# A change to a kernel

A Trainium2 kernel in raw Bass. Each change is traced through the code before it is run; then its result is given, and at the end why.

## The inputs

From the reference program:

~~~python
D_MODEL = 1024
BATCH = 1
SEQ = 1024
DEPTH = 2
N_MIXERS = 2
ROPE_THETA = 500000.0
NORM_EPS = 1e-6
Q_BLOCK = 128
MLA_HEADS = 16
MLA_Q_LORA = 384
MLA_KV_LORA = 256
MLA_NOPE = 64
MLA_ROPE = 32
MLA_V = 64
MLA_QK = MLA_NOPE + MLA_ROPE
MLA_DOWN = MLA_Q_LORA + MLA_KV_LORA + MLA_ROPE
DIFF_HEADS = 8
DIFF_HEAD_DIM = 64
DIFF_V = 2 * DIFF_HEAD_DIM
DIFF_ROPE = DIFF_HEAD_DIM // 4
DIFF_QK_WIDTH = DIFF_HEADS * 2 * DIFF_HEAD_DIM
DIFF_V_WIDTH = DIFF_HEADS * DIFF_V
DIFF_QKV = 2 * DIFF_QK_WIDTH + DIFF_V_WIDTH
D_FF = 2816
CONV_WIDTH = 3
N_MLA_LAYERS = (DEPTH + N_MIXERS - 1) // N_MIXERS
N_DIFF_LAYERS = DEPTH // N_MIXERS
kernel_name = 'hybrid_mla_diffattn_convffn_encoder'
_drawn_inputs = setup_inputs
def setup_inputs(seed: int = 0) -> dict:
    key = jax.random.key(seed)
    ks = jax.random.split(key, 24)
    f32 = jnp.float32
    def dense(k, lead, fan_in, fan_out):
        return jax.random.normal(k, lead + (fan_in, fan_out), f32) * fan_in ** -0.5
    def gain(k, shape):
        return 1.0 + 0.02 * jax.random.normal(k, shape, f32)
    na, nb = (N_MLA_LAYERS,), (N_DIFF_LAYERS,)
    return {
        'x': jax.random.normal(ks[0], (BATCH, SEQ, D_MODEL), f32),
        'positions': jnp.broadcast_to(jnp.arange(SEQ, dtype=jnp.int32), (BATCH, SEQ)),
        'attn_norm_g': gain(ks[1], (DEPTH, D_MODEL)),
        'ffn_norm_g': gain(ks[2], (DEPTH, D_MODEL)),
        'final_norm_g': gain(ks[3], (D_MODEL,)),
        'mla_w_down': dense(ks[4], na, D_MODEL, MLA_DOWN),
        'mla_q_norm_g': gain(ks[5], na + (MLA_Q_LORA,)),
        'mla_kv_norm_g': gain(ks[6], na + (MLA_KV_LORA,)),
        'mla_w_uq': dense(ks[7], na, MLA_Q_LORA, MLA_HEADS * MLA_QK),
        'mla_w_ukv': dense(ks[8], na, MLA_KV_LORA, MLA_HEADS * (MLA_NOPE + MLA_V)),
        'mla_w_o': dense(ks[9], na, MLA_HEADS * MLA_V, D_MODEL),
        'diff_w_qkv': dense(ks[10], nb, D_MODEL, DIFF_QKV),
        'diff_lam_q1': 0.1 * jax.random.normal(ks[11], nb + (DIFF_HEAD_DIM,), f32),
        'diff_lam_k1': 0.1 * jax.random.normal(ks[12], nb + (DIFF_HEAD_DIM,), f32),
        'diff_lam_q2': 0.1 * jax.random.normal(ks[13], nb + (DIFF_HEAD_DIM,), f32),
        'diff_lam_k2': 0.1 * jax.random.normal(ks[14], nb + (DIFF_HEAD_DIM,), f32),
        'diff_w_o': dense(ks[15], nb, DIFF_V_WIDTH, D_MODEL),
        'ffn_w_up': dense(ks[16], (DEPTH,), D_MODEL, 2 * D_FF),
        'ffn_conv_w': jax.random.normal(ks[17], (DEPTH, CONV_WIDTH, 2 * D_FF), f32) * CONV_WIDTH ** -0.5,
        'ffn_conv_b': 0.02 * jax.random.normal(ks[18], (DEPTH, 2 * D_FF), f32),
        'ffn_w_down': dense(ks[19], (DEPTH,), D_FF, D_MODEL),
    }
def setup_inputs(seed=0):
    import zlib
    import numpy as np
    out = dict(_drawn_inputs(seed))
    spreads = {}
    factors = {'final_norm_g': 26.928,
     'mla_q_norm_g': 8.0,
     'mla_kv_norm_g': 8.0,
     'diff_lam_k2': 146.992,
     'ffn_norm_g': 8.0,
     'diff_lam_q1': 14.074,
     'diff_lam_k1': 38.126,
     'diff_lam_q2': 25.392,
     'ffn_conv_b': 8.0,
     'diff_w_qkv': 3.197,
     'diff_w_o': 3.214}
    for name, (base, spread) in spreads.items():
        noise = np.random.default_rng([zlib.crc32(name.encode()), seed]).standard_normal(out[name].shape)
        drawn = base * np.exp(spread * noise) if base else spread * noise
        out[name] = __import__('jax').numpy.asarray(drawn.astype(out[name].dtype))
    for name, factor in factors.items():
        out[name] = (out[name] * factor).astype(out[name].dtype)
    return out
~~~

## The kernel

This version passes the check below. Parts that the changes do not touch are left out, as marked.

~~~python
import math
from contextlib import ExitStack
import numpy as np
import concourse.bass as bass
from concourse import mybir
F32 = mybir.dt.float32
F32R = mybir.dt.float32r
I32 = mybir.dt.int32
ACT = mybir.ActivationFunctionType
ALU = mybir.AluOpType
AX_X = mybir.AxisListType.X
P = 128
# ... lines 13 to 22 left out
CQ, CKV = MLA_Q_LORA // P, MLA_KV_LORA // P
# ... lines 24 to 32 left out
FT = D_FF // P
GROUPS = FT // 2
# ... lines 35 to 40 left out
KB = 1024
HX_AT = 28928
WEIGHTS_AT = HX_AT - 512 - 24 * KB
HX_HI_AT, HX_LO_AT = HX_AT, HX_AT + 56 * KB
X_IN_AT = HX_LO_AT + 56 * KB
RAW_AT = X_IN_AT + 32 * KB
SUMS_AT = RAW_AT + 8 * KB
LOCAL_HI_AT = SUMS_AT + 6 * KB
LOCAL_LO_AT = LOCAL_HI_AT + 6 * KB
PARTS_AT = LOCAL_LO_AT + 6 * KB
# ... lines 51 to 54 left out
LATENT_AT = 155392
# ... lines 56 to 72 left out
def need(eng, sem, count):
    if isinstance(count, int) and count <= 0:
        return
    eng.wait_ge(sem, count)
def flat(ap):
    return ap.rearrange("p a n -> p (a n)")
def by_half(buf, first=0):
    return lambda k, half: buf[:, first + k, half * HALF:(half + 1) * HALF]
class Norm:
    def __init__(self, sem, tag, n, width, stat, per_tile=False):
# ... lines 83 to 101 left out
        return sum(1 for q, _ in done if q % 2 == k % 2)
# ... lines 103 to 178 left out
    for i, (squares, half, ready, count) in enumerate(parts):
# ... lines 180 to 200 left out
        self.lo_done = sem("unscaled_lo")
# ... lines 202 to 231 left out
    def __init__(self, sem, tag, space, used=None, count=lambda n: n, total=0):
        self.raw, self.hi, self.lo = space
        self.total = total
        self.loaded, self.hi_done, self.lo_done = sem(tag + "_loaded"), sem(tag + "_hi_done"), sem(tag + "_lo_done")
        self.used, self.count = used or sem(tag + "_used"), count
def weight_space(sb, tag, tiles=KT):
    return [sb(tag + part, [P, tiles, P], dt) for part, dt in (("_raw", F32), ("_hi", F32R), ("_lo", F32R))]
class Ahead:
    def __init__(self, slots, sources):
        self.slots, self.sources = slots, sources
    def load(self, sp, old):
        for w, last, source in zip(self.slots, old, self.sources):
            if last:
                sp.wait_ge(last.hi_done, last.total)
                sp.wait_ge(last.lo_done, last.total)
            sp.dma_start(w.raw[:], source).then_inc(w.loaded, 16)
# ... lines 248 to 258 left out
def split_high(act, w, n, used=None):
# ... lines 260 to 262 left out
    act.activation(w.hi[:], w.raw[:], ACT.Copy).then_inc(w.hi_done, 1)
def split_low(pool, w, n):
    pool.wait_ge(w.hi_done, n + 1)
    pool.tensor_tensor(w.lo[:], w.raw[:], w.hi[:].bitcast(F32), ALU.subtract).then_inc(w.lo_done, 1)
def wait_weight(pe, w, n):
    pe.wait_ge(w.hi_done, n + 1)
    pe.wait_ge(w.lo_done, n + 1)
# ... lines 270 to 308 left out
        table, to, rows = tables[i]
# ... lines 310 to 315 left out
EARLY_SPLITS, EARLY_PRODUCTS = 5, 2
def project_phase(nc, tag, x, hh, hl, w_dram, cst, ones, attn_dram, outputs, x_dram, spill_dram, nm, out_norm, slots,
                  ahead, acc=None, early=None):
    with ExitStack() as c:
        def sb(name, shape, dt):
            return c.enter_context(nc.sbuf_tensor(tag + name, shape, dt))
        def sem(name):
            return nc.alloc_semaphore(name=tag + name)
# ... lines 324 to 329 left out
        if acc is None:
            acc = [c.enter_context(nc.psum_tensor(f"{tag}acc{s}", [P, SEQ], F32)) for s in range(2)]
# ... lines 332 to 338 left out
        total = c.enter_context(nc.psum_tensor(tag + "total", [P, SEQ], F32))
# ... lines 340 to 350 left out
        block = c.enter_context(nc.Block())
        @block.sync
        def _(sp):
# ... lines 354 to 356 left out
            sp.dma_start(slots[2].raw[:], w_dram[2]).then_inc(slots[2].loaded, 16)
# ... lines 358 to 370 left out
        def _(act):
            if normed:
                norm_act(act, nm)
            else:
                for k, half in own_splits:
                    cols = slice(half * HALF, (half + 1) * HALF)
                    act.activation(hh[:, k, cols], o_raw[:, k, cols], ACT.Copy).then_inc(o_hi, 1)
# ... lines 378 to 399 left out
        def _(pool):
# ... lines 401 to 407 left out
        def _(dve):
            if normed:
                norm_dve(dve, nm)
            else:
                for i, (k, half) in enumerate(own_splits):
                    cols = slice(half * HALF, (half + 1) * HALF)
                    dve.wait_ge(o_hi, i + 1)
                    dve.tensor_tensor(hl[:, k, cols], o_raw[:, k, cols], hh[:, k, cols].bitcast(F32),
                                      ALU.subtract).then_inc(o_lo, 1)
# ... lines 417 to 446 left out
        def _(pe):
# ... lines 448 to 450 left out
            def column(m, half, k):
                w, cols = slots[m % 3], slice(half * HALF, (half + 1) * HALF)
                high, low = early if early and half == 0 and k < EARLY_SPLITS else (hh, hl)
# ... lines 454 to 489 left out
        self.hi_done, self.lo_done, self.total, self.used, self.count = hi_done, lo_done, total, used, count
B11, B22, B21, T2, T1, T3, T4 = range(7)
B12 = T4
PAIRS = FT
HIGH_AT = {B11: 0, B21: 1, B22: 2, T3: 6, T2: 8, T1: 9, T4: 12}
LOW_AT = {B22: 3, B11: 4, B21: 5, T3: 7, T2: 10, T1: 11, T4: 13}
# ... lines 496 to 509 left out
class UpBlocks:
    def __init__(self, nc, layer, spaces):
        def at(name, shape, dt, offset):
            return nc.alloc_sbuf_tensor_at(f"up{layer}_{name}", shape, dt, offset=offset)
        def sem(name):
            return nc.alloc_semaphore(name=f"up{layer}_{name}")
        local_raw = at("raw", [P, 2, KT, P], F32, RAW_AT)
        self.raw = [[spaces[0][0][:], spaces[1][0][:]], [local_raw[:, 0], local_raw[:, 1]]]
        self.sums = at("sums", [P, 3, 4, P], F32, SUMS_AT)
# ... lines 519 to 521 left out
        first, second = slice(0, 4), slice(4, 8)
# ... lines 523 to 527 left out
        self.summed, self.hi_done, self.lo_done = sem("summed"), sem("block_hi"), sem("block_lo")
        self.plain = [WeightSlot(sem, "plain0", spaces[0]), WeightSlot(sem, "plain1", [spaces[1][0], *value])]
    def block_raw(self, par, name):
        first, second = slice(0, 4), slice(4, 8)
# ... lines 532 to 535 left out
def add_sums(pool, w, p, par, loaded):
    pool.wait_ge(w.raw_loaded[par], loaded)
    pool.tensor_tensor(w.block_raw(par, "S1"), w.block_raw(par, "A21"), w.block_raw(par, "A22"),
                       ALU.add).then_inc(w.summed, 1)
    pool.wait_ge(w.summed, 4 * p - 3)
    pool.tensor_tensor(w.block_raw(par, "S2"), w.block_raw(par, "S1"), w.block_raw(par, "A11"),
                       ALU.subtract).then_inc(w.summed, 1)
    pool.wait_ge(w.summed, 4 * p - 2)
    pool.tensor_tensor(w.block_raw(par, "S4"), w.block_raw(par, "A12"), w.block_raw(par, "S2"),
                       ALU.subtract).then_inc(w.summed, 1)
def block_high(act, w, p, par, name):
    act.activation(w.hi[name], w.block_raw(par, name), ACT.Copy).then_inc(w.hi_done, 1)
def block_low(pool, w, p, par, name):
    pool.wait_ge(w.hi_done, block_no(p, name))
    pool.tensor_tensor(w.lo[name], w.block_raw(par, name), w.hi[name].bitcast(F32),
                       ALU.subtract).then_inc(w.lo_done, 1)
class UpAhead:
    def __init__(self, blocks, up_dram):
        self.blocks, self.up_dram = blocks, up_dram
    def load(self, sp, old):
        for s in range(2):
            sp.wait_ge(old[s].hi_done, old[s].total)
            sp.wait_ge(old[s].lo_done, old[s].total)
            sp.dma_start(self.blocks.raw[0][s], self.up_dram[s]).then_inc(self.blocks.plain[s].loaded, 16)
        for s in range(2):
            sp.dma_start(self.blocks.raw[1][s], self.up_dram[2 + s]).then_inc(self.blocks.raw_loaded[1], 16)
    def split_high(self, act, old):
        split_high(act, self.blocks.plain[1], 0)
        act.wait_ge(self.blocks.summed, 3)
        for name in ("S4", "S2", "S1"):
            block_high(act, self.blocks, 1, 1, name)
        act.wait_ge(old[0].used, old[0].count(old[0].total))
# ... lines 568 to 572 left out
            block_low(pool, self.blocks, 1, 1, name)
        split_low(pool, self.blocks.plain[0], 0)
STEPS = ((0, 2), (4, 2), (8, 2), (12, 1), (14, 2), (18, 2))
SHORT = 3
ORDER = ("P1", "P2", "P3", "P6", "P5", "P7", "P4")
# ... lines 578 to 624 stand in the diff
    tag = f"ffn{layer}_"
    with ExitStack() as c:
        def at(name, shape, dt, offset):
            return nc.alloc_sbuf_tensor_at(tag + name, shape, dt, offset=offset)
        def sem(name):
            return nc.alloc_semaphore(name=tag + name)
        blocks_of_x = at("b", [P, 14, 4, HALF], F32R, HX_AT)
        b_hi = {t: blocks_of_x[:, place] for t, place in HIGH_AT.items()}
        b_lo = {t: blocks_of_x[:, place] for t, place in LOW_AT.items()}
        parts = at("parts", [P, 3, HALF], F32, PARTS_AT)
        s1, u2, v = [parts[:, i, :] for i in range(3)]
        conv = at("conv", [P, 2, SEQ], F32, CONV_AT)
        warm = at("warm", [P, 1], F32, WARM_AT)
# ... lines 638 to 646 left out
        ADDS, NACC = 2 * KT, 8
        down_a = at("down_raw", [P, 2, KT, P], F32, X_IN_AT + 24 * KB)
        down_a_hi, down_a_lo = [at("down" + part, [P, 2, KT, P], F32R, HX_AT + 8 * KB * place[B22])
                                for part, place in (("_hi", HIGH_AT), ("_lo", LOW_AT))]
        last_hi, last_lo = [at("last" + part, [P, 2, KT, P], F32R, HX_AT + 8 * KB * place[T4])
                            for part, place in (("_hi", HIGH_AT), ("_lo", LOW_AT))]
# ... lines 653 to 655 left out
        def down_parts(g, s):
            if isinstance(g, int) and g == GROUPS - 1:
                return [last_hi[:, 0], last_hi[:, 1]], [last_lo[:, 0], last_lo[:, 1]]
            return down_hi[s], down_lo[s]
        y_at = ((X_IN_AT, X_IN_AT + 8 * KB, X_IN_AT + 16 * KB),
                (LOCAL_HI_AT, HX_AT + 8 * KB * HIGH_AT[T3], HX_AT + 8 * KB * LOW_AT[T3]))
        y_raw, y_hi, y_lo = [[at(f"y_{part}{s}", [P, 2, SEQ], dt, y_at[s][i]) for s in range(2)]
                             for i, (part, dt) in enumerate((("raw", F32), ("hi", F32R), ("lo", F32R)))]
# ... lines 664 to 666 left out
        raw_loaded, summed, hi_done, lo_done = blocks.raw_loaded, blocks.summed, blocks.hi_done, blocks.lo_done
        raw, w_hi, w_lo, block_raw = blocks.raw, blocks.hi, blocks.lo, blocks.block_raw
# ... lines 669 to 673 left out
        silu_done, y_done, y_stored = sem("silu_done"), sem("y_done"), sem("y_stored")
        if prepared is None:
            y_loaded = [sem(f"y_loaded{s}") for s in range(2)]
            down_loaded = [sem(f"down_loaded{s}") for s in range(2)]
            d_hi, d_lo = sem("down_hi"), sem("down_lo")
# ... lines 679 to 685 stand in the diff
        if prepared is not None:
            tiles = [at(f"tiles{i}", [P, 4, SEQ], F32, (X_IN_AT, RAW_AT)[i]) for i in range(2)]
            y_block = [[at(f"y_block_{part}{i}", [P, 2, HALF], F32R, HX_AT + 8 * KB * place + 4 * KB * z)
                        for z, part in enumerate(("hi", "lo"))] for i, place in enumerate(PLACES)]
            slack = [at("weights_" + part, [P, KT, P], F32R, WARM_AT + 512 + 4 * KB * z) for z, part in enumerate(("hi", "lo"))]
            raw_too = [at(f"weights_raw{i}", [P, KT, P], F32R, WEIGHTS_AT + 12 * KB * i) for i in range(2)]
            weights = [[slack[0][:], slack[1][:]], [raw_too[0][:], raw_too[1][:]],
                       [spaces[0][1][:], spaces[0][2][:]], [spaces[1][1][:], spaces[1][2][:]]]
            short_at = HX_AT + 8 * KB * HIGH_AT[T2]
            short_raw, short_lo, short_hi = [at("short_" + n, [P, 2, UNIT, P], dt, to) for n, dt, to in
                                             (("raw", F32, short_at), ("lo", F32R, short_at), ("hi", F32R, SUMS_AT + 14 * KB))]
            sq_part = at("sq_part", [P, 8, HALF], F32, X_IN_AT)
            tiles_loaded = [sem(f"tiles_loaded{i}") for i in range(2)]
            weights_loaded = [sem(f"weights_loaded{i}") for i in range(W_RING)]
            y_hi_done, y_lo_done, y_diff = sem("y_hi_done"), sem("y_lo_done"), sem("y_diff")
            short_loaded, short_summed, short_hi_done, short_lo_done = [
                sem("short_" + n) for n in ("loaded", "summed", "hi_done", "lo_done")]
        def ring(n):
            return n if n < 7 * SHORT else n - 7
        def quarter(s, name):
            size, buf = STEPS[s][1], tiles[s % 2]
            upper, lower = buf[:, 0:size, :], buf[:, size:2 * size, :]
            left, right = slice(0, HALF), slice(HALF, SEQ)
            return {B11: upper[:, :, left], T3: upper[:, :, left], T1: upper[:, :, right], B21: lower[:, :, left],
                    T4: lower[:, :, left], B22: lower[:, :, right], T2: lower[:, :, right]}[name]
        BLOCK = {"P1": B11, "P3": B22, "P2": B21, "P6": T2, "P5": T1, "P7": T3, "P4": T4}
# ... lines 712 to 715 left out
        def block_hi(act, n):
# ... lines 717 to 724 left out
            act.activation(parts_of(n)[0], quarter(s, name), ACT.Copy).then_inc(y_hi_done, 1)
        def block_lo(pool, n):
            pool.wait_ge(y_hi_done, n + 1)
            hi, lo = parts_of(n)
            pool.tensor_tensor(lo, quarter(n // 7, BLOCK[ORDER[n % 7]]), hi.bitcast(F32), ALU.subtract).then_inc(y_lo_done, 1)
        def tiles_count(s):
            return 16 * sum(2 * size for i, (_, size) in enumerate(STEPS[:s + 1]) if i % 2 == s % 2)
        def difference(pool, s, name):
# ... lines 733 to 736 left out
            else:
                pool.wait_ge(y_diff, 4 * s + i)
                pool.wait_ge(y_lo_done, 7 * s + {T2: 3, T3: 1, T4: 2}[name])
            pool.tensor_tensor(quarter(s, name), quarter(s, minuend), quarter(s, subtrahend), ALU.subtract).then_inc(y_diff, 1)
# ... lines 741 to 762 left out
        if prepared is None:
            last_use = [LastUse(d_hi, d_lo, 4 * (GROUPS - 1), acc_ready, lambda n: ADDS * (GROUPS - 1)) for s in range(2)]
# ... lines 765 to 791 left out
        def t_part(buf, t, q):
            return buf[t][:, 2 * q:2 * q + 2, :]
        def cycles(eng, cycle):
            cycle(1, 1, 1)
            cycle(2, 0, 2)
            with eng.Fori(1, (PAIRS - 2) // 2) as i:
                cycle(2 * i + 1, 1, i + 1)
                cycle(2 * i + 2, 0, i + 2)
            cycle(PAIRS - 1, 1, PAIRS // 2)
# ... lines 801 to 809 stand in the diff
        def vec(base, s, pair):
            return vecs[:, bass.ds(pair + (base + FT * s), 1)]
        block = c.enter_context(nc.Block())
        @block.sync
        def _(sp):
            def load_raw(p, par):
                for s in range(2):
                    sp.dma_start(raw[par][s], up_dram[bass.ds(2 * p + s, 1)].rearrange("a p k m -> (a p) k m")) \
# ... lines 818 to 826 left out
            def load_tiles(s):
                first, size = STEPS[s]
                for j in range(2 * size):
                    sp.wait_ge(y_stored, 16 * (first + j + 1))
                    sp.dma_start(tiles[s % 2][:, j, :], y_dram[first + j]).then_inc(tiles_loaded[s % 2], 16)
            def load_weights(n):
                slot, at, first = ring(n) % W_RING, P * WEIGHT_AT[ORDER[n % 7]], 4 * (n // 7 - (n // 7 > SHORT))
                for z in range(2):
                    sp.dma_start(weights[slot][z].rearrange("p (u e) m -> p u (e m)", e=2).bitcast(F32),
                                 prepared[first:first + 4, z, :, at:at + 2 * P].rearrange("u p c -> p u c")) \
                      .then_inc(weights_loaded[slot], 16)
            def load_short():
                for u in range(2):
                    for r in range(2):
                        for a in range(2):
                            k, to = 4 * u + r, 4 * r + 2 * a
                            sp.dma_start(short_raw[:, u, to:to + 2, :], down_dram[STEPS[SHORT][0] + a, :, k:k + 3:2, :]) \
                              .then_inc(short_loaded, 16)
# ... lines 845 to 851 left out
            for s in range(2):
                sp.wait_ge(up[s].hi_done, 1)
                sp.wait_ge(up[s].lo_done, 1)
            load_raw(2, 0)
            def cycle(p, par, m):
# ... lines 857 to 867 left out
                elif not (isinstance(p, int) and p == PAIRS - 2):
                    sp.wait_ge(lo_done, block_no(p, "A22"))
# ... lines 870 to 873 left out
            with sp.Fori(1, (PAIRS - 4) // 2) as i:
# ... lines 875 to 879 left out
            sp.wait_ge(lo_done, block_no(PAIRS - 2, "A22"))
# ... lines 881 to 886 left out
            sp.wait_ge(prod, product_no(PAIRS - 1, "P5"))
            if prepared is None:
                load_y(1, 1)
            if prepared is not None:
                store_y(PAIRS - 1)
# ... lines 892 to 913 stand in the diff
                load_y(g, s)
                load_down(g, s)
            fetch(2, 0)
# ... lines 917 to 927 stand in the diff
        def _(act):
            def free(p, name):
                if isinstance(p, int) and p == 1:
                    return 3 if name in ("A11", "A12") else 0
                return product_no(p - 1, PRODUCT_OF[name])
            def t_high(t):
                for q in range(2):
# ... lines 935 to 938 left out
                    act.activation(t_part(b_hi, t, q), t_raw(t, q), ACT.Copy).then_inc(t_hi, 1)
# ... lines 940 to 950 left out
            def copy_first(par, p):
                act.wait_ge(prod, product_no(p, "P1"))
                need(act, u2_done, p - 1)
                act.activation(s1, bank(BANK_A[par]), ACT.Copy).then_inc(s1_done, 1)
# ... lines 955 to 963 left out
            def cycle(p, par, m):
                act.wait_ge(summed, 4 * p)
# ... lines 966 to 976 left out
                if not is_last(p):
                    if not begin:
                        first_high(p + 1, 1 - par, m)
                    act.wait_ge(summed, 4 * p + 3)
# ... lines 981 to 1005 left out
            def down_high_y(g, s, m):
                act.wait_ge(y_loaded[s], 32 * m)
                for j in range(2):
                    act.activation(y_hi[s][:, j, :], y_raw[s][:, j, :], ACT.Copy).then_inc(d_hi, 1)
            def down_high_w(g, s, m):
                act.wait_ge(down_loaded[s], 32 * m)
                for j in range(2):
                    act.activation(down_parts(g, s)[0][j], down_raw[s][j], ACT.Copy).then_inc(d_hi, 1)
# ... lines 1014 to 1019 left out
            if prepared is not None:
                for n in range(3, PHASES):
                    block_hi(act, n)
                    if n in (18, 22):
                        u = (n - 18) // 4
                        act.wait_ge(y_stored, 16 * PAIRS)
                        act.wait_ge(short_summed, 4 * u + 4)
                        act.activation(short_hi[:, u], short_raw[:, u], ACT.Copy).then_inc(short_hi_done, 1)
                act.activation(warm[:], ones[:, 0:1], ACT.Sqrt)
                act.wait_ge(y_lo_done, LAST)
# ... lines 1030 to 1040 left out
            def step(g, s, m):
                if isinstance(g, int) and g == 0:
                    return
                if isinstance(g, int) and g == 1:
                    act.wait_ge(prod, product_no(PAIRS - 1, "P4"))
                else:
                    act.wait_ge(acc_ready, ADDS * g - ADDS)
                down_high_y(g, s, m)
                down_high_w(g, s, m)
                for j in range(2):
                    prepare.split_high(act, g - 1, j)
# ... lines 1052 to 1059 stand in the diff
                    ahead.split_high(act, last_use)
                if 0 < k < KT - 2:
                    unscaled_square(act, unscaled, k - 1)
        @block.gpsimd
        def _(pool):
            def t_low(t):
                for q in range(2):
                    pool.wait_ge(t_hi, T_STEPS.index((t, q)) + 1)
                    pool.tensor_tensor(t_part(b_lo, t, q), t_raw(t, q), t_part(b_hi, t, q).bitcast(F32),
                                       ALU.subtract).then_inc(t_lo_pool, 1)
# ... lines 1070 to 1073 left out
            def cycle(p, par, m):
                pool.wait_ge(lo_done, block_no(p, "S2"))
                pool.tensor_tensor(block_raw(par, "S3"), block_raw(par, "A11"), block_raw(par, "A21"),
                                   ALU.subtract).then_inc(summed, 1)
                block_low(pool, blocks, p, par, "S3")
                begin = isinstance(p, int) and p == 1
                if begin:
                    block_low(pool, blocks, p + 1, 1 - par, "A11")
                if not is_last(p):
                    pool.wait_ge(lo_done, block_no(p, "S3"))
# ... lines 1084 to 1095 left out
            def down_low_y(g, s):
                for j in range(2):
                    pool.wait_ge(d_hi, 4 * g + (j + 1))
                    pool.tensor_tensor(y_lo[s][:, j, :], y_raw[s][:, j, :], y_hi[s][:, j, :].bitcast(F32),
                                       ALU.subtract).then_inc(d_lo, 1)
# ... lines 1101 to 1116 left out
            def step(g, s, m):
                begin = isinstance(g, int) and g == 0
                if not begin:
                    down_low_y(g, s)
                if begin:
                    pool.wait_ge(prod, product_no(PAIRS - 1, "P3"))
                for j in range(2):
                    pool.wait_ge(d_hi, 4 * g + (j + 3))
                    hi, lo = down_parts(g, s)
                    pool.tensor_tensor(lo[j], down_raw[s][j], hi[j].bitcast(F32), ALU.subtract).then_inc(d_lo, 1)
                if not begin:
                    prepare.split_low(pool, g - 1, 0)
# ... lines 1129 to 1131 left out
        def _(dve):
# ... lines 1133 to 1137 left out
            def t_low(t):
                for q in range(2):
                    dve.wait_ge(t_hi, T_STEPS.index((t, q)) + 1)
                    dve.tensor_tensor(t_part(b_lo, t, q), t_raw(t, q), t_part(b_hi, t, q).bitcast(F32),
                                      ALU.subtract).then_inc(t_lo_dve, 1)
            def t_block(t):
                for q in range(2):
# ... lines 1145 to 1149 left out
                    dve.tensor_tensor(t_raw(t, q), minuend, subtrahend, ALU.subtract).then_inc(t_done, 1)
# ... lines 1151 to 1192 left out
            def add_down(g):
                end = unscaled and isinstance(g, int) and g == GROUPS - 1
                for m in range(KT - 1 if end else KT):
                    if isinstance(g, int) and g == 0:
                        dve.wait_ge(x_back[m], 16)
                    for half in range(2):
                        n = 2 * m + half
# ... lines 1200 to 1208 stand in the diff
                    if end and 4 <= m < 4 + unscaled.EARLY_ADDS - 1:
                        unscaled_add(dve, unscaled, m - 3)
            if unscaled:
                groups(dve, lambda g, s, m: add_down(g))
                return
            for n in range(PHASES):
# ... lines 1215 to 1217 left out
                    for to in TARGETS[name]:
                        if s == 0:
                            dve.wait_ge(x_back[2 * q + (to[0] == "2")], 16)
                        need(dve, acc_added, added_before(n, to, q))
                        dve.tensor_tensor(target(to, q), target(to, q), out_bank(n, q), ALU.add).then_inc(acc_added, 1)
# ... lines 1223 to 1229 stand in the diff
                    dve.tensor_tensor(short_lo[:, u], short_raw[:, u], short_hi[:, u].bitcast(F32), ALU.subtract) \
                       .then_inc(short_lo_done, 1)
            norm_mean(dve, out_norm)
            norm_rstd(dve, out_norm)
        @block.tensor
        def _(pe):
# ... lines 1236 to 1239 left out
            def product(p, name, b, t, start=True, stop=True):
                pe.wait_ge(hi_done, block_no(p, name))
                pe.wait_ge(lo_done, block_no(p, name))
# ... lines 1243 to 1246 left out
            def fourth(q):
                if isinstance(q, int) and q == 1:
# ... lines 1249 to 1319 left out
            for n in range(PHASES):
# ... lines 1321 to 1327 left out
                pe.wait_ge(y_lo_done, n + 1)
# ... lines 1329 to 1369 left out
def mla_down_phase(nc, x, hh, hl, down_dram, x_dram, pos_dram, vecs_dram, consts_dram, table_dram, vecs, cst, ones, lat, table,
                   raw, factor, acc, nkv, value, slots, ahead):
    tag = "mdn_"
    with ExitStack() as c:
        def sb(name, shape, dt):
            return c.enter_context(nc.sbuf_tensor(tag + name, shape, dt))
        def sem(name):
            return nc.alloc_semaphore(name=tag + name)
        def psum(name, cols):
            return c.enter_context(nc.psum_tensor(tag + name, [P, cols], F32))
# ... lines 1380 to 1408 left out
        block = c.enter_context(nc.Block())
        @block.sync
        def _(sp):
# ... lines 1412 to 1435 left out
        def _(act):
            def unit_high(m):
                split_high(act, slots[UNIT_USE[m][0]], UNIT_USE[m][1])
            def copy_unit(m):
                w, n = UNIT_USE[m]
                act.wait_ge(slots[w].used, n + 1)
                act.activation(raw[:, m, :], acc[m % 2][:], ACT.Copy).then_inc(unit_taken, 1)
# ... lines 1443 to 1447 left out
            for k in range(KT):
                act.wait_ge(x_loaded[k], 16)
                act.activation(hh[:, k, :], x[:, k, :], ACT.Copy, scale=gain(k)).then_inc(x_hi, 1)
# ... lines 1451 to 1460 left out
            act.activation(factor[:], rstd[:], ACT.Copy).then_inc(factor_done, 1)
# ... lines 1462 to 1487 left out
        def _(pool):
# ... lines 1489 to 1503 left out
        def _(dve):
            def scale_unit(m):
                dve.wait_ge(unit_taken, m + 1)
                dve.tensor_tensor(raw[:, m, :], raw[:, m, :], factor[:], ALU.mult).then_inc(unit_scaled, 1)
            dve.memset(ones[:], 1.0).then_inc(ones_set, 1)
            for k in range(KT):
                dve.wait_ge(x_hi, k + 1)
                dve.scalar_tensor_tensor(hl[:, k, :], x[:, k, :], gain(k), hh[:, k, :].bitcast(F32),
                                         ALU.mult, ALU.subtract).then_inc(x_lo, 1)
# ... lines 1513 to 1553 left out
        def _(pe):
# ... lines 1555 to 1595 left out
class ValueWeights:
    def __init__(self, nc, source):
        def sem(name):
            return nc.alloc_semaphore(name="values_" + name)
        self.source = source
        self.hi = nc.alloc_sbuf_tensor_at("values_hi", [P, CKV, MLA_HEADS * MLA_V], F32R, offset=VALUE_HI_AT)
        self.raw = nc.alloc_sbuf_tensor_at("values_raw", [P, CKV, MLA_HEADS * MLA_V], F32, offset=VALUE_LO_AT)
        self.lo = nc.alloc_sbuf_tensor_at("values_lo", [P, CKV, MLA_HEADS * MLA_V], F32R, offset=VALUE_LO_AT)
        self.loaded, self.hi_done, self.lo_done = sem("loaded"), sem("hi_done"), sem("lo_done")
    def load(self, sp):
        sp.dma_start(self.raw[:], self.source).then_inc(self.loaded, 16)
# ... lines 1607 to 1612 left out
def mla_attention_phase(nc, lat, table, q_dram, key_dram, cst, outputs, s_ps, factor, nkv, value, wq, wk, proj_ready, ahead, early):
# ... lines 1614 to 1620 left out
    with ExitStack() as c:
        def sb(name, shape, dt):
            return c.enter_context(nc.sbuf_tensor(tag + name, shape, dt))
        def sem(name):
            return nc.alloc_semaphore(name=tag + name)
        def psum(name, cols):
            return c.enter_context(nc.psum_tensor(tag + name, [P, cols], F32))
# ... lines 1628 to 1670 left out
        def pairs(eng, head):
# ... lines 1672 to 1680 left out
        block = c.enter_context(nc.Block())
        @block.sync
        def _(sp):
            def load(w, n, source, tile):
                load_weight(sp, w, n, source[bass.ds(tile, 1)].rearrange("a p k m -> (a p) k m"))
# ... lines 1686 to 1694 left out
        def _(act):
# ... lines 1696 to 1799 left out
        def _(pool):
# ... lines 1801 to 1853 left out
        def _(dve):
# ... lines 1855 to 1941 left out
        def _(pe):
            def project(w, content, base, total, half, free, first=0, end=None):
                cols = slice(half * HALF, (half + 1) * HALF)
                end = total if end is None else end
# ... lines 1946 to 2071 left out
def latent_attention(nc, space, weight_spaces, x_dram, pos_dram, vecs_dram, consts_dram, down_dram, q_dram, key_dram, value_dram, table_dram,
                     vecs, cst, ones, s_ps, ahead, early):
    def sem(name):
        return nc.alloc_semaphore(name=name)
# ... lines 2076 to 2081 left out
    with ExitStack() as c:
        def sb(name, shape, dt):
            return c.enter_context(nc.sbuf_tensor(name, shape, dt))
# ... lines 2085 to 2088 left out
        with nc.sbuf_tensor("mdn_hh", [P, KT, SEQ], F32R) as hh, nc.sbuf_tensor("mdn_hl", [P, KT, SEQ], F32R) as hl:
            raw = nc.alloc_sbuf_tensor_at("mdn_raw", [P, CQ + CKV, SEQ], F32, offset=LATENT_AT)
# ... lines 2091 to 2095 left out
def diff_attention_phase(nc, x, hh, hl, w_dram, table_dram, lam_dram, x_dram, attn_dram, vecs, cst, ones, nm, unscaled, pending,
# ... lines 2097 to 2100 left out
    with ExitStack() as c:
        def sb(name, shape, dt):
            return c.enter_context(nc.sbuf_tensor(tag + name, shape, dt))
        def sem(name):
            return nc.alloc_semaphore(name=tag + name)
        def psum(name, cols):
            return c.enter_context(nc.psum_tensor(tag + name, [P, cols], F32))
# ... lines 2108 to 2164 left out
        LAST_UNITS = {4: (0, 0, 2), 5: (1, 2, 2), 6: (2, 4, 1), 7: (3, 5, 1)}
        UNITS = 4 * DIFF_HEADS + 1
        def unit_at(h, t, first, scores, more):
            if not scores:
                return (4 * h, 6, 2) if t == 1 else None
            if not more and t >= LAG_V - 1:
                j, tile, count = LAST_UNITS[t]
# ... lines 2172 to 2197 left out
        def pairs(eng, head):
# ... lines 2199 to 2213 left out
        block = c.enter_context(nc.Block())
        @block.sync
        def _(sp):
            def load(w, n, h, part):
                load_weight(sp, w, n, w_dram[bass.ds(3 * h + part, 1)].rearrange("a p k m -> (a p) k m"))
# ... lines 2219 to 2248 left out
        def _(act):
# ... lines 2250 to 2265 left out
            def high_parts(h, parity, use):
                act.wait_ge(rotated_ready, turn_no(h, use))
                cols = slice(HALF, SEQ) if use in SECOND else slice(0, HALF)
                high = key_hi[parity] if use in (K0, K1) else q_hi
# ... lines 2270 to 2273 left out
            def slot(h, parity, t, n, first, scores, more):
# ... lines 2275 to 2294 left out
                if unit:
                    u, tile, count = unit
# ... lines 2297 to 2375 left out
        def _(pool):
# ... lines 2377 to 2429 left out
        def _(dve):
# ... lines 2431 to 2566 left out
        def _(pe):
# ... lines 2568 to 2604 left out
            def values(h, parity, t, unit):
                u, first_tile, count = unit
# ... lines 2607 to 2680 left out
def final_norm_phase(nc, x, out_dram, vecs, cst, nm):
    tag = "fin_"
    with ExitStack() as c:
        staging = nc.alloc_sbuf_tensor_at(tag + "staging", [P, KT, SEQ], F32, offset=HX_AT)
        rstd, rstd_again = [c.enter_context(nc.psum_tensor(tag + n, [P, SEQ], F32)) for n in ("rstd", "rstd_again")]
        stored, spread_again, gained, copied, pool_scaled = [
            nc.alloc_semaphore(name=tag + n) for n in ("stored", "spread_again", "gained", "copied", "pool_scaled")]
# ... lines 2688 to 2692 left out
        block = c.enter_context(nc.Block())
        @block.sync
        def _(sp):
# ... lines 2696 to 2705 left out
        def _(act):
# ... lines 2707 to 2714 left out
        def _(pool):
# ... lines 2716 to 2722 left out
        def _(dve):
# ... lines 2724 to 2726 left out
        def _(pe):
# ... lines 2728 to 2735 left out
def encoder_trunk(nc, x, pos, vecs_in, consts_in, mla_down, mla_q, mla_keys, mla_values, mla_o, up0, down0, diff_qkv,
# ... lines 2737 to 2741 left out
    blocks_dram = nc.dram_tensor("down_blocks", (FULL_UNITS, 2, P, UNIT * P), F32, kind="Internal").ap()
    with ExitStack() as c:
        def sb(name, shape, dt):
            return c.enter_context(nc.sbuf_tensor(name, shape, dt))
# ... lines 2746 to 2779 left out
        with nc.sbuf_tensor("x_first", [P, KT, SEQ], F32) as x_first:
            unscaled = Unscaled(diff_norm, lambda n: nc.alloc_semaphore(name=n), x_first, hh, hl,
                                lambda k: vecs[:, V_ATTN_G + KT * DIFF_LAYER + k:V_ATTN_G + KT * DIFF_LAYER + k + 1])
            with nc.cleanup_on_exit():
                pending = ffn_phase(nc, 0, xs, x_first, x_spill, y_dram, up0, down0, vecs, cst, ones, ffn0_norm, diff_norm,
                                    unscaled, up_blocks[0], spaces, Ahead(qkv, (diff_qkv[1], diff_qkv[0])),
                                    prepare=Prepare(nc, down1, blocks_dram))
# ... lines 2787 to 2876 left out
~~~

## The check

Each version is built for the chip and then run in the instruction-level simulator with its race detector on. The run must end, and the outputs must be finite and agree with the reference within bounds. A version can fail by a data race, a semaphore race, a deadlock, NaN or inf, wrong values, a read of memory that it has not written, or a refusal by the build. The simulator fills memory that was never written with NaN and refuses most reads of bytes that still belong to an earlier tile.

## Change 1, to the kernel above

~~~diff
--- before.py
+++ after.py
@@ -578,47 +578,48 @@
 WEIGHT_AT = {"P1": 0, "P2": 2, "P5": 4, "P4": 6, "P7": 8, "P6": 10, "P3": 12}
 UNIT = 14
 FULL_UNITS = 4 * (len(STEPS) - 1)
-def sum_blocks(dve, buf, summed, count):
-    def block(at):
-        return buf[:, at:at + 2, :]
+def sum_blocks(dve, block, summed, count):
     for i, (to, a, b, op) in enumerate(((8, 0, 4, ALU.subtract), (4, 4, 6, ALU.add), (10, 4, 0, ALU.subtract),
                                         (12, 2, 10, ALU.subtract))):
         need(dve, summed, count + i if i else 0)
         dve.tensor_tensor(block(to), block(a), block(b), op).then_inc(summed, 1)
 class Prepare:
     def __init__(self, nc, source, dest):
-        def at(name, dt, offset):
-            return [nc.alloc_sbuf_tensor_at(f"prepare_{name}{j}", [P, UNIT, P], dt, offset=offset + 8 * KB * j) for j in range(2)]
+        def at(name, dt, offset, apart):
+            return [nc.alloc_sbuf_tensor_at(f"prepare_{name}{j}", [P, UNIT, P], dt, offset=offset + apart * j) for j in range(2)]
         def sem(name):
             return nc.alloc_semaphore(name=f"prepare_{name}")
         self.source, self.dest, self.pairs = source, dest, FULL_UNITS // 2
-        raw_at, hi_at = HX_AT + 8 * KB * HIGH_AT[B11], HX_AT + 8 * KB * LOW_AT[B11]
-        self.raw, self.low, self.high = at("raw", F32, raw_at), at("low", F32R, raw_at), at("high", F32R, hi_at)
-        self.loaded, self.stored, self.summed, self.hi_done, self.lo_done = [
-            [sem(f"{n}{j}") for j in range(2)] for n in ("loaded", "stored", "summed", "high", "low")]
+        self.raw = [nc.alloc_sbuf_tensor_at(f"prepare_raw{b}", [P, 2, 16, P], F32, offset=HX_AT + 32 * KB * b) for b in range(2)]
+        self.low, self.high = at("low", F32R, RAW_AT, 7 * KB), at("high", F32R, PARTS_AT, 7 * KB)
+        self.loaded = [[sem(f"loaded{b}_{j}") for j in range(2)] for b in range(2)]
+        self.summed = sem("summed")
+        self.stored, self.hi_done, self.lo_done = [[sem(f"{n}{j}") for j in range(2)] for n in ("stored", "high", "low")]
     def load(self, sp, i, j):
-        need(sp, self.stored[j], 32 * i)
+        need(sp, self.lo_done[j], i - 1)
         step, q = (2 * i + j) // 4, (2 * i + j) % 4
         first = STEPS[step + (step >= SHORT)][0]
         for r in range(2):
-            sp.dma_start(self.raw[j][:, 4 * r:4 * r + 4, :],
+            sp.dma_start(self.raw[i % 2][:, j, 4 * r:4 * r + 4, :],
                          self.source[first:first + 4, :, 2 * q + r, :].rearrange("a p m -> p a m")) \
-              .then_inc(self.loaded[j], 16)
+              .then_inc(self.loaded[i % 2][j], 16)
     def store(self, sp, i, j):
         sp.wait_ge(self.lo_done[j], i + 1)
         for z, part in enumerate((self.high[j], self.low[j])):
             sp.dma_start(self.dest[2 * i + j, z], flat(part).bitcast(F32)).then_inc(self.stored[j], 16)
     def wait_stored(self, eng, j):
         eng.wait_ge(self.stored[j], 32 * self.pairs)
-    def sums(self, dve, i, j):
-        dve.wait_ge(self.loaded[j], 32 * i + 32)
-        sum_blocks(dve, self.raw[j], self.summed[j], 4 * i)
+    def sums(self, dve, i):
+        for j in range(2):
+            dve.wait_ge(self.loaded[i % 2][j], 32 * (i // 2) + 32)
+        sum_blocks(dve, lambda at: self.raw[i % 2][:, :, at:at + 2, :], self.summed, 4 * i)
     def split_high(self, act, i, j):
-        act.wait_ge(self.summed[j], 4 * i + 4)
-        act.activation(self.high[j][:], self.raw[j][:], ACT.Copy).then_inc(self.hi_done[j], 1)
+        act.wait_ge(self.summed, 4 * i + 4)
+        need(act, self.stored[j], 32 * i)
+        act.activation(self.high[j][:], self.raw[i % 2][:, j, 0:UNIT, :], ACT.Copy).then_inc(self.hi_done[j], 1)
     def split_low(self, eng, i, j):
         eng.wait_ge(self.hi_done[j], i + 1)
-        eng.tensor_tensor(self.low[j][:], self.raw[j][:], self.high[j][:].bitcast(F32), ALU.subtract) \
+        eng.tensor_tensor(self.low[j][:], self.raw[i % 2][:, j, 0:UNIT, :], self.high[j][:].bitcast(F32), ALU.subtract) \
            .then_inc(self.lo_done[j], 1)
 def ffn_phase(nc, layer, x, x_out, x_dram, y_dram, up_dram, down_dram, vecs, cst, ones, nm, out_norm, unscaled, blocks, spaces,
               ahead, prepare=None, prepared=None):
@@ -679,7 +680,7 @@
         acc_ready, acc_added = sem("acc_ready"), sem("acc_added")
         x_back = [sem(f"x_back{k}") for k in range(KT)]
         PHASES, W_RING, B_RING = 7 * len(STEPS), 4, 9
-        TILES_WITH = {7: 2, 14: 3, 28: 4, 31: 5}
+        TILES_WITH = {6: 1, 8: 2, 14: 3, 28: 4, 31: 5}
         PLACES = [HIGH_AT[B11], LOW_AT[B11], HIGH_AT[B22], LOW_AT[B22], HIGH_AT[B21], LOW_AT[B21], HIGH_AT[T3], LOW_AT[T3],
                   LOW_AT[T4]]
         FREE = ["P1", "P1", "P3", "P3", "P2", "P2", "P7", "P7", "P4"]
@@ -801,9 +802,11 @@
         def groups(eng, step):
             step(0, 0, 1)
             step(1, 1, 1)
-            with eng.Fori(1, (GROUPS - 1) // 2) as i:
+            with eng.Fori(1, (GROUPS - 3) // 2) as i:
                 step(2 * i, 0, i + 1)
                 step(2 * i + 1, 1, i + 1)
+            step(GROUPS - 3, 0, (GROUPS - 1) // 2)
+            step(GROUPS - 2, 1, (GROUPS - 1) // 2)
             step(GROUPS - 1, 0, (GROUPS + 1) // 2)
         def is_last(p):
             return isinstance(p, int) and p == PAIRS - 1
@@ -892,22 +895,23 @@
                 sp.wait_ge(prod, product_no(PAIRS - 1, "P4"))
                 load_weights(3)
                 load_x(1)
-                load_tiles(1)
-                load_short()
                 full = [n for n in range(PHASES) if n // 7 != SHORT]
                 for n in full[W_RING:]:
                     sp.wait_ge(acc_ready, 4 * full[ring(n) - W_RING] + 4)
                     if n in TILES_WITH:
                         s = TILES_WITH[n]
-                        sp.wait_ge(y_lo_done, 7 * s - 7)
+                        need(sp, y_lo_done, 7 * s - 7)
                         load_tiles(s)
+                    if n == 10:
+                        load_short()
                     load_weights(n)
                 return
             for k in range(KT):
                 sp.dma_start(x_out[:, k, :], x_dram[:, k, :]).then_inc(x_back[k], 16)
             store_y(PAIRS - 1)
-            for j in range(2):
-                prepare.load(sp, 0, j)
+            for i in range(2):
+                for j in range(2):
+                    prepare.load(sp, i, j)
             def fetch(g, s):
                 sp.wait_ge(d_hi, 4 * g - 4)
                 sp.wait_ge(d_lo, 4 * g - 4)
@@ -917,11 +921,12 @@
             for i in range(prepare.pairs):
                 if i + 3 < GROUPS:
                     fetch(i + 3, (i + 3) % 2)
+                if i == prepare.pairs - 1:
+                    ahead.load(sp, last_use)
                 for j in range(2):
+                    if i + 2 < prepare.pairs:
+                        prepare.load(sp, i + 2, j)
                     prepare.store(sp, i, j)
-                    if i + 1 < prepare.pairs:
-                        prepare.load(sp, i + 1, j)
-            ahead.load(sp, last_use)
             for j in range(2):
                 prepare.wait_stored(sp, j)
         @block.scalar
@@ -1052,8 +1057,12 @@
             groups(act, step)
             act.activation(warm[:], ones[:, 0:1], ACT.Sqrt)
             for k in range(KT - 1):
-                if k in (0, 2):
-                    prepare.wait_stored(act, k // 2)
+                if k == 0:
+                    for j in range(2):
+                        act.wait_ge(prepare.lo_done[j], prepare.pairs)
+                if k == 1:
+                    for j in range(2):
+                        prepare.wait_stored(act, j)
                 act.wait_ge(acc_added, ADDS * (GROUPS - 1) + 2 * k + 2)
                 unscaled_high(act, unscaled, k)
                 if k == 0:
@@ -1200,9 +1209,12 @@
                         dve.wait_ge(acc_ready, ADDS * g + (n + 1))
                         xm = x_out[:, m, half * HALF:(half + 1) * HALF]
                         dve.tensor_tensor(xm, xm, bank(DOWN_BANKS[n % NACC]), ALU.add).then_inc(acc_added, 1)
-                    if not end and m in (1, 4):
-                        prepare.sums(dve, g, m // 4)
-                    if m == 7 and not end:
+                    first = isinstance(g, int) and g == 0
+                    if first and m == 3:
+                        prepare.sums(dve, 0)
+                    if not end and m == 6 and not (isinstance(g, int) and g == prepare.pairs - 1):
+                        prepare.sums(dve, g + 1)
+                    if not end and m == (7 if first else 4):
                         prepare.split_low(dve, g, 1)
                     if end and 0 < m <= unscaled.EARLY_LOWS:
                         unscaled_low(dve, unscaled, m - 1)
@@ -1223,7 +1235,7 @@
                 if s == 1 and name in ("P2", "P7"):
                     u = int(name == "P7")
                     dve.wait_ge(short_loaded, 16 * 8)
-                    sum_blocks(dve, short_raw[:, u], short_summed, 4 * u)
+                    sum_blocks(dve, lambda at: short_raw[:, u, at:at + 2, :], short_summed, 4 * u)
                 if s == 2 and name in ("P2", "P7"):
                     u = int(name == "P7")
                     dve.wait_ge(short_hi_done, u + 1)
~~~

### Trace

1. The hunks in order.
- `sum_blocks` takes a function `block` in place of a buffer.
- `Prepare`: `raw` becomes two [P,2,16,P] buffers at HX_AT and HX_AT+32 KB. `low` moves to RAW_AT and `high` to PARTS_AT, each 7 KB apart. `loaded` becomes 2x2 semaphores and `summed` one. `sums`, `split_high` and `split_low` index with `i % 2`.
- `TILES_WITH` gains 6:1, and 7:2 becomes 8:2.
- `groups` peels steps GROUPS-3 and GROUPS-2.
- Prepared SP branch: tiles(1) moves to n=6 and `load_short` to n=10.
- SP in layer 0: two prepare rounds are preloaded, `ahead.load` moves to the last trip, and loads run two rounds ahead.
- ACT tail waits on `lo_done` at k=0 and `stored` at k=1.
- DVE `add_down`: new places for `sums` and `split_low`.
- The short call passes a lambda.

2. Placement, in KB from HX_AT. Slots 0 and 1 cover 0..16, slots 4 and 5 cover 32..48, X_IN is 112, RAW 144, SUMS 152, LOCAL_HI 158, LOCAL_LO 164 and PARTS 170. `raw[0]` is 0..16 and `raw[1]` 32..48. `low` is 144..151 and 151..158, `high` 170..177 and 177..184. In the down phase `y_raw[1]` is 158..166, `down_a_hi`/`down_a_lo` are 16..32, y hi/lo of s=1 are 48..64 and `last` is 96..112. None of these overlaps the new places. `low[1]` ends exactly where `y_raw[1]` begins.

3. Do the preloads into slots 4 and 5 hit a live operand? Those slots hold the low parts of B11 and B21. The old loads at this point overwrote their high parts in slots 0 and 1, after `sp.wait_ge(prod, product_no(PAIRS - 1, "P5"))`. By `BLOCK`, B11 and B21 belong to P1 and P2. TensorE matmuls complete in program order, per the Trainium skill's TensorE page. The up product order is left out, so this closes only as far as P1 and P2 precede P5 there.

4. Prepare counts on the SP side. GROUPS = 11 and pairs = 10. `load(0)` and `load(1)` have `need` counts -1 and 0, so they do not wait. At i=0, `load(2, j)` waits `lo_done[j]` >= 1, and raw[0] was then read by both splits of round 0. At i=5, `load(7, j)` waits >= 6. At i=9 there is no load, and `store(9)` waits 10. Round 0's load brings `loaded[0][j]` to 32, round 2's to 64, and `32 * (i // 2) + 32` gives 32 and 64. Nothing for a third round in one buffer is in flight early, so no increment can be mistaken.

5. Output buffers. `split_high(i)` waits `stored[j]` >= 32*i, which is both stores of round i-1. `low(i)` waits `hi_done[j]` >= i+1, which follows that wait. Both rewrites are ordered behind the DMA reads.

6. Is there a cycle? DVE at g=0 runs sums(0) at m=3, sums(1) at m=6 and split_low(0,1) at m=7. ACT step 1 needs `acc_ready` >= 0 and `summed` >= 4, and supplies `hi_done`. At g=5, split_low(5,1) comes at m=4 and needs ACT step 6, which waits for `acc_ready` 16*5, already reached by groups 0..4. Its summed count 24 came from DVE at g=4, and `stored` 32*5 comes from SP trip 4. At g=9 no sums run, thanks to the peel. `ahead.load` at i=9 waits d_hi and d_lo 40. Group 9's operands were fetched at i=6, and pool step 9 makes its low parts before split_low(8,0). No cycle appears.

7. The peel. The old loop ran i=1..4 over g=2..9. The new one runs i=1..3 over g=2..7, then integers 8, 9 and 10 with m = 5, 5, 6. Parities and counts agree with the loop, and `g == prepare.pairs - 1` is now met by an integer.

8. What is `i` in the methods for g=2..7? `with eng.Fori(1, (GROUPS - 3) // 2) as i` emits a device loop. Its index is not a Python integer, as `isinstance(g, int)` throughout and `bass.ds(2 * p + s, 1)` show. DVE calls `prepare.sums(dve, g + 1)` with g = 2*i. ACT calls `prepare.split_high(act, g - 1, j)`, and pool and DVE call `split_low` with such values.
Old bodies used it only in counts, such as `4 * i + 4` and `32 * i + 32`; their lists were indexed by the integer `j`. New bodies evaluate `self.loaded[i % 2][j]` and `self.raw[i % 2]` on Python lists. A Python list takes an integer index, while an expression over a loop register has no value when the kernel is traced. The surrounding code passes `s` and `par` as separate literals for just this, while `Prepare` receives no `s`. SP is unaffected, because `for i in range(prepare.pairs)` gives integers.

9. Could the modulus fold? (2*i + 1) % 2 is constant mathematically. No printed line reduces a loop expression with `%`, and none indexes a list with one. Folding to an integer would be needed in all four engine paths. Without it, tracing stops at the first such call inside the loop: `split_high` on ACT, whose block precedes pool and DVE. This is the finding; the remaining uncertainty is the expression class.

10. Does `high` at 170..184 meet the last y store in layer 0? `parts` is 170..176, and `conv` is [P,2,SEQ], 8 KB, at an offset left out. In layer 1 ACT writes `short_hi` at 166..180 only after `act.wait_ge(y_stored, 16 * PAIRS)`. In layer 0 `split_high(0, j)` waits `summed` and a zero `stored` count. `summed` follows prepare loads issued after `store_y(PAIRS - 1)`, but the Trainium skill's DMA page says one queue does not order completions. This is a possible data race. The source of `store_y` and the waits in `load_y` are left out, so it stays a suspicion.

11. Layer 1 loads. At n=6 SP waits `acc_ready` 12 and loads tiles(1), first needed by phase 7. At n=8 it waits 20 and `y_lo_done` 7, so all reads of tiles(0) are finished. At n=10 it waits 28, which is phase 6 complete, then issues 8 short loads. DVE waits 128 after phase 8, whose weights were already issued at n=8. No cycle.

12. Operands. `raw[...][:, :, at:at+2, :]` is [P,2,2,128] on all three operands in SBUF at partition 0, legal for VectorE. Units 0..7 are loaded and 8..13 are written by the sums before the [0:UNIT] read. Units 14 and 15 are never read.

13. ACT tail. Raw reads end with `lo_done` 10 on both j before `unscaled_high(0)`, and the stores are awaited before k=1. The old waits at k=0 and k=2 match 4 KB columns from HX_AT, so `hh` columns 0..3 cover raw[0].

14. Ranking. The list index by a loop expression is met while building, on every schedule. The possible race of step 10 comes only after that. The counts and cycles close. The forecast is a build that stops at `self.raw[i % 2]`, with a data race as the next candidate if the modulus does fold.

Verdict before the run: the build refuses it (chance of passing: 32 in 100).

### Result

The version passed the check. It also gave the right result on a Trainium2 chip.

## Why change 1 passed

A near version failed with a semaphore race:

~~~text
SemaphoreRace: DVE (I-6727) waits for semaphore $209 prepare_loaded0 >= 32, which can be met by SP (I-5522) (incremented it to 16), SP (I-5523) (incremented it to 32) and also by SP (I-5526) (incremented it to 48), SP (I-5527) (incremented it to 64): on hardware the wait may pass after either.
~~~

From that version to this one (the hunks that bear on the fault; 6 others are left out):

~~~diff
--- before.py
+++ after.py
@@ -593,8 +591,9 @@
             return nc.alloc_semaphore(name=f"prepare_{name}")
         self.source, self.dest, self.pairs = source, dest, FULL_UNITS // 2
-        self.raw = [at(f"raw{b}_", F32, HX_AT + 32 * KB * b, 8 * KB) for b in range(2)]
+        self.raw = [nc.alloc_sbuf_tensor_at(f"prepare_raw{b}", [P, 2, 16, P], F32, offset=HX_AT + 32 * KB * b) for b in range(2)]
         self.low, self.high = at("low", F32R, RAW_AT, 7 * KB), at("high", F32R, PARTS_AT, 7 * KB)
-        self.loaded, self.stored, self.summed, self.hi_done, self.lo_done = [
-            [sem(f"{n}{j}") for j in range(2)] for n in ("loaded", "stored", "summed", "high", "low")]
+        self.loaded = [[sem(f"loaded{b}_{j}") for j in range(2)] for b in range(2)]
+        self.summed = sem("summed")
+        self.stored, self.hi_done, self.lo_done = [[sem(f"{n}{j}") for j in range(2)] for n in ("stored", "high", "low")]
     def load(self, sp, i, j):
         need(sp, self.lo_done[j], i - 1)
@@ -602,7 +601,7 @@
         first = STEPS[step + (step >= SHORT)][0]
         for r in range(2):
-            sp.dma_start(self.raw[i % 2][j][:, 4 * r:4 * r + 4, :],
+            sp.dma_start(self.raw[i % 2][:, j, 4 * r:4 * r + 4, :],
                          self.source[first:first + 4, :, 2 * q + r, :].rearrange("a p m -> p a m")) \
-              .then_inc(self.loaded[j], 16)
+              .then_inc(self.loaded[i % 2][j], 16)
     def store(self, sp, i, j):
         sp.wait_ge(self.lo_done[j], i + 1)
@@ -611,14 +610,15 @@
     def wait_stored(self, eng, j):
         eng.wait_ge(self.stored[j], 32 * self.pairs)
-    def sums(self, dve, i, j):
-        dve.wait_ge(self.loaded[j], 32 * i + 32)
-        sum_blocks(dve, self.raw[i % 2][j], self.summed[j], 4 * i)
+    def sums(self, dve, i):
+        for j in range(2):
+            dve.wait_ge(self.loaded[i % 2][j], 32 * (i // 2) + 32)
+        sum_blocks(dve, lambda at: self.raw[i % 2][:, :, at:at + 2, :], self.summed, 4 * i)
     def split_high(self, act, i, j):
-        act.wait_ge(self.summed[j], 4 * i + 4)
+        act.wait_ge(self.summed, 4 * i + 4)
         need(act, self.stored[j], 32 * i)
-        act.activation(self.high[j][:], self.raw[i % 2][j][:], ACT.Copy).then_inc(self.hi_done[j], 1)
+        act.activation(self.high[j][:], self.raw[i % 2][:, j, 0:UNIT, :], ACT.Copy).then_inc(self.hi_done[j], 1)
     def split_low(self, eng, i, j):
         eng.wait_ge(self.hi_done[j], i + 1)
-        eng.tensor_tensor(self.low[j][:], self.raw[i % 2][j][:], self.high[j][:].bitcast(F32), ALU.subtract) \
+        eng.tensor_tensor(self.low[j][:], self.raw[i % 2][:, j, 0:UNIT, :], self.high[j][:].bitcast(F32), ALU.subtract) \
            .then_inc(self.lo_done[j], 1)
 def ffn_phase(nc, layer, x, x_out, x_dram, y_dram, up_dram, down_dram, vecs, cst, ones, nm, out_norm, unscaled, blocks, spaces,
~~~

The riskiest point is that SP now issues prepare rounds 0 and 1 back to back, since `need(sp, self.lo_done[j], i - 1)` does not wait for i = 0 or 1.

The near version counted both rounds on one `self.loaded[j]`. The message names exactly that for `prepare_loaded0`: DVE waits for 32, the first two DMAs reach 16 and 32, and two more reach 48 and 64. Only the loads for the other `j` stand between the pairs, and no wait does. The Trainium skill's DMA page gives the rule. Each engine posts its own increments, so two DMAs in flight on one semaphore can satisfy a wait before the earlier one has landed.

Here `.then_inc(self.loaded[i % 2][j], 16)` gives rounds 0 and 1 different semaphores. Round 2 returns to `loaded[0][j]`, but only after `lo_done[j]` >= 1. That split follows `hi_done`, which follows `summed` >= 4, which follows DVE's wait of 32. Later rounds repeat this chain, with the wait `32 * (i // 2) + 32`. The two row DMAs of a round share a semaphore, but the wait asks for their full sum.

Indexing `raw[i % 2]` inside `Fori` builds too: both versions do it and both reached the simulator.

The trace in hindsight. Step 8 went wrong, and step 9 leaned on it. From `with eng.Fori(1, (GROUPS - 3) // 2) as i` it assumed that `self.raw[i % 2]` cannot select from a Python list. That the index is not an `int` does not show that its remainder has no build-time value. The printed argument is `2 * i` plus a constant, so `% 2` is the same on every trip. Step 9 saw this and then treated the lack of a printed precedent as evidence. How the builder resolves the index is likely folding; the run shows only that it works. Step 9 also speaks of four engine paths, but only ACT, pool and DVE pass loop values, since SP uses a Python `range`, as step 8 says.

Step 4 had the deciding facts, rounds 0 and 1 both unblocked and separate counts per parity, and rightly concluded that no increment can be mistaken. It did not say that one shared count for rounds 0 and 1 would be a semaphore race. Step 6 misread one wait: for g == 1 ACT takes `act.wait_ge(prod, product_no(PAIRS - 1, "P4"))`, not `acc_ready` >= 0. The cycle check survives. Step 10's possible race over `high` was not reported for the passing version.

To carry over. When a change lets DMA loads run one round further ahead, check that rounds in flight together count on different semaphores, or that each wait on a shared one asks for their full sum, and that the increments of each reuse are ordered after the earlier wait or after the increments that wait counted. A loop value of the form 2*i + c taken modulo 2 should not by itself be forecast as a build refusal.
